# A change to a kernel

A Trainium2 kernel in raw Bass. Each change is traced through the code before it is run; then its result is given, and at the end why.

## The inputs

From the reference program:

~~~python
D_MODEL = 1024
BATCH = 1
SEQ = 2048
DEPTH = 1
DEC_BATCH = 8
DEC_SEQ = 4
PAST_LEN = 2048
PAGE_SIZE = 128
C_CONV = 512
CONV_W = 31
N_HEADS = 8
N_KV_HEADS = 4
HEAD_DIM = 64
Q_PER_KV = N_HEADS // N_KV_HEADS
ATTN_W = N_HEADS * HEAD_DIM
N_IDX_HEADS = 8
IDX_DIM = 64
TOPK_MAX = 256
Q_BLOCK = 128
N_GROUPS = 4
EXP_PER_GROUP = 8
N_EXPERTS = N_GROUPS * EXP_PER_GROUP
EXPERT_TOP_K = 2
D_EXPERT = 256
MOE_BLOCK = 128
DN_ALPHA = (2 * DEPTH) ** 0.25
DN_BETA = (8 * DEPTH) ** -0.25
LN_EPS = 1e-5
SPLIT_SIZES = (C_CONV, C_CONV, N_HEADS * HEAD_DIM, N_KV_HEADS * HEAD_DIM, N_KV_HEADS * HEAD_DIM,
               N_IDX_HEADS * IDX_DIM, IDX_DIM, N_IDX_HEADS, 2 * D_MODEL)
N_IN = sum(SPLIT_SIZES)
SPLIT_POINTS = tuple(np.cumsum(SPLIT_SIZES)[:-1].tolist())
kernel_name = 'hybrid_conformer_dsa_hmoe_step'
~~~

## The kernel

This version passes the check below. Parts that the changes do not touch are left out, as marked.

~~~python
from contextlib import ExitStack
import concourse.bass as bass
from concourse import mybir
F32 = mybir.dt.float32
I32 = mybir.dt.int32
ALU = mybir.AluOpType
ACT = mybir.ActivationFunctionType
AX = mybir.AxisListType
P = 128
D = 1024
KD = D // P
T = 2048
DB, DS = 8, 4
S = DB * DS
# ... lines 15 to 20 left out
NH, NKV, HD = 8, 4, 64
# ... lines 22 to 58 left out
    def sb(self, name, shape, dt=F32):
        return self.ctx.enter_context(self.nc.sbuf_tensor(self.tag + name, shape, dt))
# ... lines 61 to 126 left out
    for first, each, points, last in ((EARLY_AT, 2, ((0, 0), (0, 1), (1, 1)), NE_STEPS),
                                      (LATER_AT, 1, ((0, 0), (0, 1), (1, 0), (1, 1), (2, 0), (2, 1)), len(STEPS))):
# ... lines 129 to 166 left out
def front(nc, c, arena, early, edges, kT, kiT, later, wi_tok):
# ... lines 168 to 170 left out
    with Phase(nc, "p_") as ph:
# ... lines 172 to 231 left out
        turned, x_hi_done, x_kept, acc_full, acc_kept, w_hi_done, glu_done, conv_done = (
            ph.sem(n) for n in ("turned", "x_hi_done", "x_kept", "acc_full", "acc_kept", "w_hi_done", "glu_done", "conv_done"))
# ... lines 234 to 265 left out
        with ph.block() as block:
            @block.sync
            def _(sp):
                w_in = c.inp["w_in"][0].rearrange("(k p) n -> p k n", p=P)
                def weights(n):
# ... lines 271 to 410 left out
            def _(pe):
                def turn(half, j):
                    i = 2 * (8 * half + j)
                    n = rows_in(half, j)
                    pe.wait_ge(x_loaded[j], 16 * (half + 1 if j < 8 else 1))
                    if half and j == 0:
                        pe.wait_ge(scaled, 2)
                    for h in range(2):
                        if i + h >= 4:
                            pe.wait_ge(x_kept, i + h - 3)
                        for k in range(4):
                            f = (4 * h + k) * P
                            m = nc.tensor.transpose(turn_bank[(i + h) % 4][:, k * P:k * P + n], xt[0:n, j, f:f + P], c.ident[0:n, 0:n])
                        m.then_inc(turned, 1)
# ... lines 425 to 430 left out
                def product(n, tb, ks):
# ... lines 432 to 434 left out
                    if ks[0] == 0:
                        if n >= 2:
                            pe.wait_ge(acc_kept, chunks_before(n - 2) + min(tb, HALVES[BLOCKS[n - 2][1]][2] - 1) + 1)
                        if n in (0, NS):
                            pe.wait_ge(x_kept, 16 * half + 2 * min(-(-(tb + 1) * width // P), 8 + half))
                        if n == 1:
                            pe.wait_ge(vec_kept, 2)
                        if n in (NS, NS + 1) and tb == 2:
                            pe.wait_ge(x_kept, 2 * len(XT))
# ... lines 444 to 449 left out
                def history():
                    pe.wait_ge(h_loaded, 32)
                    pe.wait_ge(x_kept, 16)
# ... lines 453 to 474 left out
                def mean(q):
# ... lines 476 to 478 left out
                    if q == 0:
                        pe.wait_ge(x_kept, 16)
# ... lines 481 to 501 left out
                def early_weights(later):
                    if later:
                        pe.wait_ge(x_kept, 2 * len(XT))
# ... lines 505 to 568 left out
            def _(act):
                def turn(half, j):
                    i, n = 2 * (8 * half + j), rows_in(half, j)
                    for h in range(2):
                        act.wait_ge(turned, i + h + 1)
                        if half:
                            act.wait_ge(acc_full, chunks_before(NS - 1) + (1 if j < 4 else 2))
                        nc.scalar.copy(x_hi[:, 4 * h:4 * h + 4, j * P:j * P + n], turn_bank[(i + h) % 4].rearrange("p (k t) -> p k t", k=4)[:, :, 0:n]).then_inc(x_hi_done, 1)
# ... lines 577 to 595 left out
                def keep(t):
# ... lines 597 to 606 left out
                    nc.scalar.copy(ki_tok[0:n, t % 2, :], kw[0:n, 0:HD]).then_inc(t_kept, 1)
# ... lines 608 to 722 left out
            def _(dve):
                ch = Chain(dve, s_chain)
                def turn(half, j):
                    i, n = 2 * (8 * half + j), rows_in(half, j)
                    for h in range(2):
                        dve.wait_ge(x_hi_done, i + h + 1)
                        at = slice(j * P, j * P + n)
                        nc.vector.tensor_tensor(x_lo[:, 4 * h:4 * h + 4, at], turn_bank[(i + h) % 4].rearrange("p (k t) -> p k t", k=4)[:, :, 0:n],
                                                x_hi[:, 4 * h:4 * h + 4, at].bitcast(F32), ALU.subtract).then_inc(x_kept, 1)
                def tables():
# ... lines 733 to 947 left out
    def __init__(self, ph, n, rows=P):
        self.low, self.width, self.mid, self.count, self.step, self.high, self.top, self.need = (
            ph.sb(f"th_{x}", [rows, n]) for x in ("low", "width", "mid", "count", "step", "high", "top", "need"))
# ... lines 951 to 980 left out
PACE = [0, 0, 0, 8, 8, 8, 8, 8, 12, 12, 16, 14, 14, 12, 0, 0]
# ... lines 982 to 1003 left out
def background(g, i):
    t, part = g // 4, g % 4
    first, last = PACE[t] * part // 4, PACE[t] * (part + 1) // 4
# ... lines 1007 to 1020 left out
        turn, half = 0, 0
# ... lines 1022 to 1083 left out
def attend_prompt(nc, c, early, edges, kT, kiT, later, wi_tok):
    at = Counts()
    with Phase(nc, "q_") as ph:
# ... lines 1087 to 1107 left out
        step = ph.sb("step", [P, 2])
# ... lines 1109 to 1143 left out
        with ph.block() as block:
            @block.sync
            def _(sp):
                def load_qi(j):
                    last = len(cuts(seek_length(j - 2), 512)) - 1
                    sp.wait_ge(s_full[last % 2], at.dots[j - 2, 3, last][1])
                    sp.wait_ge(s_full[0], at.dots[j - 2, 3, last // 2 * 2][1])
# ... lines 1151 to 1155 left out
                for i, (first, last) in enumerate(V_CUTS):
                    sp.dma_start(v_tok[:, first:last, :], c.out["v_prompt"][0, 0, first * P:last * P].rearrange("(t p) h d -> p t (h d)", p=P)).then_inc(v_loaded[i], 16)
# ... lines 1158 to 1205 left out
                def turn(g, x):
                    t = g // 4
                    pe.wait_ge(exp_done, 2 * g + x + 1)
                    for a, b in cuts(blocks(t), 4):
                        n = at.turns[g, x, a // 4]
                        bank_free(n)
                        for k in range(a, b):
                            m = nc.tensor.transpose(ps_t[n % 3][:, (k - a) * P:(k - a + 1) * P], sm[:, g % 2, x, k * P:(k + 1) * P], c.ident[:])
                        m.then_inc(t_full, 1)
# ... lines 1215 to 1277 left out
            def _(act):
# ... lines 1279 to 1287 left out
                def keep_turned(g, x):
                    if g:
                        act.wait_ge(pv_done, 2 * g)
                    for a, b in cuts(blocks(g // 4), 4):
                        n = at.turns[g, x, a // 4]
                        act.wait_ge(t_full, n + 1)
                        nc.scalar.copy(pT[:, x, a:b, :], ps_t[n % 3][:, 0:(b - a) * P].rearrange("p (b q) -> p b q", q=P)).then_inc(t_kept, 1)
                def keep_raw(t):
# ... lines 1296 to 1298 left out
                    nc.scalar.copy(o_raw[:, t % 2], ps_o[:]).then_inc(o_kept, 1)
                def keep_out(t):
# ... lines 1301 to 1304 left out
                    nc.scalar.copy(oT_st[:, t % 2], ps_t[n % 3][:].rearrange("p (b q) -> p b q", q=P)).then_inc(t_kept, 1)
# ... lines 1306 to 1331 left out
                def keep_branch(i):
# ... lines 1333 to 1336 left out
                    nc.scalar.copy(conv_b[:, i % 2], ps_t[n % 3][:]).then_inc(t_kept, 1)
# ... lines 1338 to 1371 left out
            def _(dve):
# ... lines 1373 to 1483 left out
                for g in range(NSLOT):
                    t, nxt = g // 4, (g + 1) // 4
                    last, here = (dotted_in(g - 1) if g else None), dotted_in(g)
# ... lines 1487 to 1511 left out
            def _(pool):
# ... lines 1513 to 1559 left out
                for bp in range(2):
                    for x in range(2):
                        pool.indirect_dma_start(index_rows_of(c, bp)[:, x, :], None, c.inp["cache_kidx"][0].rearrange("n (a s) d -> (n a) (s d)", s=SLOTS),
                                                bass.IndirectOffsetOnAxis(ap=c.row_no[:, 2 * bp + x:2 * bp + x + 1], axis=0)).then_inc(c.kid_loaded[bp], 16)
# ... lines 1564 to 1578 left out
def gather_keys(pool, c, dst, u):
    g, t, b = key_unit(u)
    k_rows = c.inp["cache_k"][0].rearrange("n (a s) h d -> (n a) (s h d)", s=4)
    pool.indirect_dma_start(dst, None, k_rows, bass.IndirectOffsetOnAxis(ap=c.row4[:, t, b:b + 1], axis=0)).then_inc(c.k_loaded[u % KR], 16)
# ... lines 1583 to 1607 left out
NG, NE, EPG, F = 4, 32, 8, 256
NL = NG + NE
NTL = NT + 1
CT = 4
HB = P // CT
NHB = (2 * TT - NE) // HB + NE
NBLK = (NHB + CT - 1) // CT
# ... lines 1615 to 1659 left out
def prepare(nc, c, mem, y_s, room, branch_weights, first):
    with Phase(nc, "n_") as ph:
# ... lines 1662 to 1700 left out
        with ph.block() as block:
# ... lines 1702 to 1720 left out
            def _(pool):
                index_rows = c.inp["cache_kidx"][0].rearrange("n (a s) d -> (n a) (s d)", s=SLOTS)
                for bp in range(2, 4):
                    for x in range(2):
                        pool.indirect_dma_start(index_keys_of(bp)[:, x, :], None, index_rows,
                                                bass.IndirectOffsetOnAxis(ap=c.row_no[:, 2 * bp + x:2 * bp + x + 1], axis=0)).then_inc(c.kid_loaded[bp], 16)
# ... lines 1727 to 1745 left out
            def _(pe):
                def index_turn(k):
# ... lines 1748 to 1752 left out
                    for i in range(4):
                        at = (4 * m + i) * 2 * HD
                        last = nc.tensor.transpose(pI[k % 2][:, i * P:(i + 1) * P], index_keys_of(2 * g + b // 2)[:, b % 2, at:at + 2 * HD], c.ident[:])
                    last.then_inc(i_turned, 1)
# ... lines 1757 to 1792 left out
                def turn(u):
                    pe.wait_ge(k_loaded[u % KR], 16 * (u // KR + 1))
                    for gh in range(2):
                        e = 2 * u + gh
                        if e >= 5:
                            pe.wait_ge(kept[(e - 5) % 2], (e - 5) // 2 + 1)
                        elif e >= 3:
                            pe.wait_ge(i_kept[e - 3], 8)
                        for s in range(4):
                            k = s * 2 * P + gh * P
                            m = nc.tensor.transpose(ptk[e % 5][:, s * P:(s + 1) * P], kk[u % KR][:, k:k + P], c.ident[:])
                        m.then_inc(turned, 1)
# ... lines 1805 to 1849 left out
            def _(act):
                def index_keep(k):
                    g, b, m = index_place(k)
                    act.wait_ge(i_turned, k + 1)
                    nc.scalar.copy(index_turned(g)[:, b, m, :], pI[1][:]).then_inc(i_kept[1], 1)
# ... lines 1855 to 1861 left out
                def keep_sums(n):
                    act.wait_ge(sum_full, 4)
                    nc.scalar.copy(natural(n), pD[1][32 * n:32 * n + 32, :].rearrange("r (s p) -> r s p", s=4)).then_inc(sum_kept[1], 1)
                def keep(u):
# ... lines 1866 to 1871 left out
                    nc.scalar.copy(kT[:, j % 2, u % 4, 1, :], ptk[(2 * u + 1) % 5][:]).then_inc(kept[1], 1)
# ... lines 1873 to 1892 left out
            def _(dve):
# ... lines 1894 to 1917 left out
                def weights():
# ... lines 1919 to 1986 left out
def mix(nc, c, mem, y_s, room, wc, wa, branch_weights, first, logits, pk):
    NB = T // 512
    items = [ORDER[4 * b:4 * b + 4] if b < LAST_BLOCK else ORDER[4 * b:] for b in range(NB)]
    with Phase(nc, "x2_") as ph:
# ... lines 1991 to 2030 left out
        pX, pS = ph.ps("X", [P, 512]), ph.ps("S", [P, 512])
        o_weights, affine, made, x_loaded = (ph.sem(n) for n in ("o_weights", "affine", "made", "x_loaded"))
        x1_stored = [ph.sem(f"x1_stored{i}") for i in range(2)]
        ab_full, m_done, c_full, c_kept, var_ready, rstd_ready, x1_ready, x_full, x_kept, r_full, r_kept, s_chain = (
            ph.sem(n) for n in ("ab_full", "m_done", "c_full", "c_kept", "var_ready", "rstd_ready", "x1_ready", "x_full", "x_kept", "r_full", "r_kept",
# ... lines 2036 to 2059 left out
        with ph.block() as block:
            @block.sync
            def _(sp):
# ... lines 2063 to 2088 left out
                for b in range(NB):
                    for f in range(2, KD):
# ... lines 2091 to 2094 left out
                        if b == 0 and f == 3:
                            sp.dma_start(wo[:], w_out[:, NR:KD]).then_inc(o_weights, 16)
# ... lines 2097 to 2134 left out
            def _(pool):
                v_rows = c.inp["cache_v"][0].rearrange("n (a s) h d -> (n a) (s h d)", s=2)
                def values(k):
# ... lines 2138 to 2142 left out
                    for b in range(4):
                        pool.indirect_dma_start(vv[:, k % 2, b, :], None, v_rows,
                                                bass.IndirectOffsetOnAxis(ap=c.row8[:, i, 4 * g + b:4 * g + b + 1], axis=0)).then_inc(v_loaded[k % 2], 16)
# ... lines 2146 to 2161 left out
                nc.gpsimd.iota(pk.order[:], [[0, 1], [-1, NE]], base=NE, channel_multiplier=0, allow_small_or_imprecise_dtypes=True).then_inc(made, 1)
# ... lines 2163 to 2165 left out
                for b in range(NB):
                    for f in range(KD):
                        if b == 0 and f == NR:
# ... lines 2169 to 2171 left out
                            pool.dma_start(rb[:, NG:NL], c.inp["router_expert_b"].to_broadcast([P, NE])).then_inc(affine, 16)
# ... lines 2173 to 2193 left out
            def _(pe):
# ... lines 2195 to 2317 left out
                def turn(n, h):
                    r = rows_of(ORDER[n])
                    if h == 0:
                        pe.wait_ge(x1_ready, n + 1)
                        if n:
                            pe.wait_ge(r_kept, n)
                        if n == 8:
                            pe.wait_ge(mask_used, 7)
                    else:
                        pe.wait_ge(x_kept, 2 * n + (1 if turned_into(n, 1) is pX else 0))
                    for k in range(4):
                        m = nc.tensor.transpose(turned_into(n, h)[:, k * P:k * P + r], x1[0:r, n % 2, (4 * h + k) * P:(4 * h + k + 1) * P], c.ident[0:r, 0:r])
                    m.then_inc(x_full, 1)
                def route(n):
# ... lines 2332 to 2334 left out
                    pe.wait_ge(x_kept, 2 * n + 2)
# ... lines 2336 to 2373 left out
            def _(act):
                def sample(pos):
# ... lines 2376 to 2383 left out
                    if step_of(TURN_AT, (5, 5), pos):
# ... lines 2385 to 2388 left out
                        if t == 4:
                            nc.scalar.copy(pT[0:DS, SLOTS, :], pS[0:DS, 0:P]).then_inc(p_kept, 1)
                        else:
                            nc.scalar.copy(pT[:, 4 * t:4 * t + 4, :], pS[:].rearrange("p (s r) -> p s r", s=4)).then_inc(p_kept, 1)
                    if step_of(OT_AT, (1, 1), pos):
                        g = step_of(OT_AT, (1, 1), pos)[0]
                        act.wait_ge(so_turned, 2 * g + 2)
                        for x in range(2):
                            half = slice(x * HD, (x + 1) * HD)
                            src = pS[half, 0:P].rearrange("d (b k x q) -> d x k b q", b=4, k=CB, x=2)[:, x]
                            nc.scalar.copy(oT_s[half, :, 16 * g:16 * g + 16].rearrange("d k (b q) -> d k b q", b=4), src).then_inc(so_kept, 1)
                    if pos == GATES_AT:
                        act.wait_ge(gs_turned, 4)
                        nc.scalar.copy(gates_s, pB[0]).then_inc(gs_kept, 1)
                def round_weights(k):
                    if k == 0:
                        act.wait_ge(first.wo_loaded, 16)
                    nc.scalar.copy(wo_hi[:, k], wo_raw[:, k]).then_inc(wo_hi_done, 1)
                def round_up(b, f):
                    act.wait_ge(m_done, 8 * b + f + 1)
                    nc.scalar.copy(mT_hi[:, f], raw[:, f % 2]).then_inc(m_hi_done, 1)
                def keep(n, h):
# ... lines 2411 to 2414 left out
                    nc.scalar.copy(x1T[:, 4 * h:4 * h + 4, 0:r], turned_into(n, h).rearrange("p (k t) -> p k t", k=4)[:, :, 0:r]).then_inc(x_kept, 1)
# ... lines 2416 to 2438 left out
            def _(dve):
# ... lines 2440 to 2509 left out
                def logit(n):
# ... lines 2511 to 2513 left out
                    nc.vector.tensor_tensor(logits[0:r, t, :], pX[0:r, 0:NL], rb[0:r], ALU.add).then_inc(r_kept, 1)
# ... lines 2515 to 2591 left out
        self.oh = ph.sb("oh", [P, 2, NTL, NE], mybir.dt.bfloat16)
        self.tops = ph.sb("tops", [P, 2, NTL, 1])
        self.ex = ph.sb("ex", [P, NTL, NG])
# ... lines 2595 to 2619 left out
WS, WD, LAG, FIRST = 4, 5, 3, 2
# ... lines 2621 to 2625 left out
class Weights:
    def __init__(self, ph):
# ... lines 2628 to 2630 left out
        self.d_loaded = [ph.sem(f"d_loaded{a}") for a in range(WD)]
        self.rows = ph.sb("rows", [P, 2, D])
# ... lines 2633 to 2639 left out
def gather_pair(pool, c, w, place, t):
    n = min(P, TT - t * P)
    for a in range(2):
        pool.indirect_dma_start(pair_of(w, t)[0:n, a, :], None, c.yb, bass.IndirectOffsetOnAxis(ap=place[0:n, a, t:t + 1], axis=0)).then_inc(w.ye_loaded[t % YS], 16)
def gather_first_rows(pool, c, w, first_tok):
    pool.indirect_dma_start(w.rows[:, 0, :], None, c.x1, bass.IndirectOffsetOnAxis(ap=first_tok[:, 0:1], axis=0)).then_inc(w.x_loaded[0], 16)
def gather_quarters(pool, c, w, slot_quarter, j):
    quarters = c.x1.rearrange("t (r d) -> (t r) d", r=CT)
    for x in range(CT):
        pool.indirect_dma_start(w.rows[:, j % 2, x * QD:(x + 1) * QD], None, quarters,
                                bass.IndirectOffsetOnAxis(ap=slot_quarter[:, x, j:j + 1], axis=0)).then_inc(w.x_loaded[j % 2], 16)
def load_residual(q, c, last, t):
    n = min(P, TT - t * P)
    q.dma_start(last.z[t][0:n, :], c.x1[t * P:t * P + n, :]).then_inc(last.loaded[t], 16)
def load_gate_up(q, c, w, e, slot):
    for g, name in enumerate(("w_gate", "w_up")):
        src = c.inp[name][0].rearrange("e (p k) f -> p e (k f)", k=KD)
        q.dma_start(w.gu[:, bass.ds(slot, 1), g].rearrange("p a k f -> p a (k f)"), src[:, bass.ds(e, 1)]).then_inc(w.gu_loaded[slot], 16)
def load_down(q, c, w, e, slot):
    src = c.inp["w_down"][0].rearrange("e (k p) d -> p e k d", k=2)
    q.dma_start(w.d[:, bass.ds(slot, 1)], src[:, bass.ds(e, 1)]).then_inc(w.d_loaded[slot], 16)
def route(nc, c, logits, pk, gate, place, slots, tables, last, w):
    expert_of, groups_before = tables
    first_tok, slot_quarter = slots
    BF16 = mybir.dt.bfloat16
    with Phase(nc, "r_") as ph:
# ... lines 2666 to 2695 left out
        with ph.block() as block:
# ... lines 2697 to 2722 left out
            def _(act):
# ... lines 2724 to 2726 left out
                nc.scalar.activation(pk.ex[:], pk.ex[:], ACT.Exp).then_inc(e_done, 1)
                nc.scalar.activation(ratio[:], ratio[:], ACT.Exp).then_inc(e_done, 1)
            @block.tensor
            def _(pe):
# ... lines 2731 to 2734 left out
                nc.tensor.matmul(last_sum[:, 0:NE], ones[:], flat[:, 512:512 + NE], start=True, stop=True).then_inc(sums_full, 1)
                pe.wait_ge(below_made, 2)
                nc.tensor.matmul(last_rank[:, 0:NE], below[:], flat[:, 512:512 + NE], start=True, stop=True).then_inc(rank_full, 1)
                nc.tensor.matmul(first_rank[:], below[:], flat[:, 0:512], start=True, stop=False)
                for t in range(NT - 1):
                    m = nc.tensor.matmul(first_rank[:, (t + 1) * NE:NT * NE].rearrange("p (t e) -> p t e", e=NE), ones[:],
                                         both[:, t:t + 1, :].to_broadcast([P, NT - 1 - t, NE]), start=False, stop=(t == NT - 2))
# ... lines 2742 to 2754 left out
                for x in range(CT):
                    m = nc.tensor.matmul(pquarter[:, x * NBLK:(x + 1) * NBLK], pick_tile[:, x].rearrange("p r s -> p (r s)"), slotf, start=True, stop=True)
                m.then_inc(quarters_full, 1)
            @block.vector
            def _(dve):
                ch = Chain(dve, s_chain)
                for stage in range(3):
                    pick(ch, nc, logits, pk, wk, NT - 1, NT, stage)
                ch.link(nc.vector.tensor_tensor(both[:], pk.oh[:, 0], pk.oh[:, 1], ALU.add))
# ... lines 2764 to 2766 left out
                ch.link(nc.vector.tensor_tensor(ratio[:], pk.tops[:, 1], pk.tops[:, 0], ALU.subtract))
                dve.sem_inc(e_ready, 1)
                dve.wait_ge(sums_full, 2)
                ch.link(nc.vector.tensor_reduce(cnt, all_sum[:].rearrange("p (t e) -> p e t", e=NE), AX.X, ALU.add))
                ch.link(nc.vector.tensor_tensor(cnt, cnt, last_sum[:, 0:NE], ALU.add))
# ... lines 2772 to 2781 left out
                nc.vector.tensor_scalar(exc[:], exc[:], float(NE - 1), None, ALU.min).then_inc(exc_ready, 1)
# ... lines 2783 to 2787 left out
                ch.mark(nc.vector.tensor_copy(expert_of[:], pe_row[0:1, 0:2 * ROWB]))
                dve.wait_ge(rank_full, 2)
                first = start.rearrange("p (a e) -> p a e", a=1)
                ch.mark(nc.vector.tensor_tensor(rank[:, 0:NT], first_rank[:].rearrange("p (t e) -> p t e", e=NE), first.to_broadcast([P, NT, NE]), ALU.add))
                ch.link(nc.vector.tensor_tensor(rank[:, NT], last_rank[:, 0:NE], cnt, ALU.add))
                ch.link(nc.vector.tensor_tensor(rank[:, NT], rank[:, NT], last_sum[:, 0:NE], ALU.subtract))
                ch.link(nc.vector.tensor_tensor(rank[:, NT], rank[:, NT], start, ALU.add))
                for a in range(2):
                    ch.mark(nc.vector.tensor_tensor(el[:, a], pk.oh[:, a], rank[:], ALU.mult))
                ch.sync()
                ch.link(nc.vector.tensor_reduce(placef.rearrange("p a t -> p (a t)"), el[:].rearrange("p a t e -> p (a t) e"), AX.X, ALU.add))
                ch.link(nc.vector.tensor_copy(place[:], placef))
                ch.mark(nc.vector.tensor_scalar(cut[:, :, 0], place[:], P - 1, None, ALU.bitwise_and))
                ch.link(nc.vector.tensor_scalar(cut[:, :, 1], place[:], 7, None, ALU.logical_shift_right))
# ... lines 2802 to 2812 left out
                ch.link(nc.vector.tensor_reduce(gsum[:], pk.ex[:], AX.X, ALU.add))
                ch.link(nc.vector.tensor_scalar(ratio1[:], ratio[:], 1.0, None, ALU.add))
                ch.link(nc.vector.tensor_tensor(gsum[:], gsum[:], ratio1[:], ALU.mult))
                ch.link(nc.vector.reciprocal(gate[:, 0], gsum[:, :, 0]))
                ch.link(nc.vector.tensor_tensor(gate[:, 1], gate[:, 0], ratio[:, :, 0], ALU.mult))
                dve.wait_ge(slots_full, 1)
                nc.vector.tensor_scalar(first_tok[:], pslot[:, 0:1], float(MIDDLE), None, ALU.add).then_inc(slots_known, 1)
                nc.vector.tensor_copy(slotf, pslot[:, 0:NBLK]).then_inc(slots_kept, 1)
                dve.wait_ge(tiles_made, 2 * CT)
# ... lines 2822 to 2832 stand in the diff
        d_own = ph.sb("d_own", [P, 2, D])
        wide = 2 * KD * F
        hT = [c.shared[:, wide:wide + P], c.early[:, 4 * D:4 * D + P]]
        gu_of = [None] + [m.rearrange("p (g k f) -> p g k f", g=2, k=KD) for m in (c.shared[:, 0:wide], c.late[:, 0:wide], c.late[:, wide:2 * wide])]
        d_of = [None] + [c.early[:, i * 2 * D:(i + 1) * 2 * D].rearrange("p (k d) -> p k d", k=2) for i in range(2)] + [d_own]
        pX = [ph.ps(f"X{i}", [P, 512]) for i in range(2)]
        pG = [ph.ps(f"G{i}", [P, 512]) for i in range(2)]
        pH = [ph.ps(f"H{k}", [P, 512]) for k in range(2)]
        pY = ph.ps("Y", [P, 2, 512])
        x_turned, x_kept, gu_full, sg_done, h_done, h_turned, h_kept, y_full, seen, seen_pool, gu_landed, d_landed = (
            ph.sem(n) for n in ("x_turned", "x_kept", "gu_full", "sg_done", "h_done", "h_turned", "h_kept", "y_full", "seen", "seen_pool", "gu_landed", "d_landed"))
        y_kept = ph.sem("y_kept")
        gu_kept, d_kept = ([None] + [ph.sem(f"{n}{x}") for x in range(1, CT)] for n in ("gu_kept", "d_kept"))
        CH = KD // 2
        rounds = (NBLK - 3) // 2
        def tile_of(x):
            return slice(x * HB, (x + 1) * HB)
        def part(k):
            return slice(k * P, (k + 1) * P)
        with ph.block() as block:
            @block.sync
            def _(sp):
                def groups_of(e):
                    return sp.value_load(groups_before[0:1, e:e + 1], min_val=1, max_val=NBLK)
                def next_down(e):
                    sp.wait_ge(y_full, groups_of(e) * 2 * CT + 2 * CT)
                    load_down(sp, c, w, e + WD, e % WD)
# ... lines 2860 to 2863 left out
                for j in range(SURE, NBLK):
                    sp.dma_start(c.yb[j * P:j * P + P, :], c.x1[0:P, :]).then_inc(w.y_filled, 16)
                for e in range(NE - WS):
                    sp.wait_ge(gu_full, groups_of(e) * CT + CT)
                    load_gate_up(sp, c, w, e + WS, e % WS)
                    if e >= LAG:
                        next_down(e - LAG)
                for e in range(NE - WS - LAG, NE - WD):
                    next_down(e)
                for q in range(LAG):
# ... lines 2874 to 2880 stand in the diff
                for t in range(2 * LAG, NEXT):
                    load_residual(sp, c, last, t)
# ... lines 2883 to 2889 stand in the diff
                pool.wait_ge(w.y_stored[0], (live + 1) // 2 * 16 + 16)
                pool.wait_ge(w.y_stored[1], live // 2 * 16 + 16)
                pool.sem_inc(seen_pool, 1)
                for t in range(YEARLY):
                    if t % 2 == 0:
                        pool.wait_ge(gu_full, done[t // 2] * CT + CT)
                        pool.sem_inc(seen_pool, 1)
                    gather_pair(pool, c, w, place, t)
            @block.tensor
            def _(pe):
                pe.sem_inc(gu_full, CT)
                pe.sem_inc(y_full, 2 * CT)
                def turn_first():
                    pe.wait_ge(w.x_loaded[0], 16)
                    for h in range(2):
                        for k in range(4):
# ... lines 2906 to 2912 stand in the diff
                        if k == 0:
                            pe.wait_ge(gu_landed, j + 1)
                        for x in range(CT):
# ... lines 2916 to 2922 stand in the diff
                def turn_hidden(j, k):
                    pe.wait_ge(h_done, 2 * j + (k + 5))
                    pe.wait_ge(h_kept, 2 * j + (k + 1))
                    nc.tensor.transpose(pH[k][:, 0:P], hh[:, part(k)], c.ident[:]).then_inc(h_turned, 1)
                def down(j, e):
                    pe.wait_ge(d_landed, j + 1)
                    for x in range(1, CT):
                        pe.wait_ge(d_kept[x], j + 1)
                    for k in range(2):
                        pe.wait_ge(h_kept, 2 * j + (k + 3))
                        for h in range(2):
# ... lines 2934 to 2936 left out
                            for x in range(CT):
                                cols = slice(h * 512, (h + 1) * 512)
                                weights = d_of[x][:, k, cols] if x else w.d[:, bass.ds(e % WD, 1), k, cols].rearrange("p a f -> p (a f)")
                                m = nc.tensor.matmul(pY[tile_of(x), h, :], hT[k][:, tile_of(x)], weights, start=(k == 0), stop=(k == 1))
                                if k == 1:
                                    m.then_inc(y_full, 1)
                def first_of_group(j):
# ... lines 2944 to 2952 stand in the diff
                with pe.Fori(0, rounds) as i:
                    step(2 * i + 1, 1)
                    step(2 * i + 2, 0)
                for s in range(2 * rounds + 1, NBLK):
                    step(s, s % 2)
                for k in range(2):
                    turn_hidden(NBLK - 1, k)
                down(NBLK - 1, first_of_group(NBLK - 1))
            @block.scalar
            def _(act):
                act.sem_inc(y_kept, 1)
                for b in range(2):
                    act.sem_inc(w.y_stored[b], 16)
                for slot in range(WS):
                    act.sem_inc(w.gu_loaded[slot], 32)
                for slot in range(WD):
                    act.sem_inc(w.d_loaded[slot], 16)
# ... lines 2970 to 2978 stand in the diff
                        act.wait_ge(w.gu_loaded[slot], (e + (WS - slot)) // WS * 32 + 32)
                    act.sem_inc(gu_landed, 1)
# ... lines 2981 to 2992 stand in the diff
                    nc.scalar.activation(sg[:], pG[b][:, 0:F], ACT.Silu).then_inc(sg_done, 1)
                def keep_y(i, b, j):
                    act.wait_ge(w.y_stored[b], 16 * i + 16)
                    act.wait_ge(y_full, 2 * CT * j + 4 * CT)
                    nc.scalar.copy(y[:, b, :], pY[:].rearrange("p h d -> p (h d)")).then_inc(y_kept, 1)
                def store(b, j):
# ... lines 2999 to 3020 stand in the diff
                act.wait_ge(w.y_filled, 16 * (NBLK - SURE))
                with act.Fori(SURE // 2, rounds) as i:
                    step(2 * i + 1, 1, i)
                    step(2 * i + 2, 0, i)
                for s in range(2 * rounds + 1, NBLK):
                    step(s, s % 2, (s - 1) // 2, s + 1 < NBLK)
                keep_y((NBLK - 1) // 2, (NBLK - 1) % 2, NBLK - 1)
                store((NBLK - 1) % 2, NBLK - 1)
            @block.vector
            def _(dve):
                dve.sem_inc(h_done, 4)
                dve.sem_inc(h_kept, 2)
                def middle_of(j):
                    return [None] + [dve.value_load(expert_of[0:1, bass.ds(CT * j + x, 1)], min_val=0, max_val=NE - 1) for x in range(1, CT - 1)]
                def gated(b, j, k):
# ... lines 3036 to 3038 left out
                    nc.vector.tensor_tensor(hh[:, at], sg[:, at], pG[b][:, F + k * P:F + (k + 1) * P], ALU.mult).then_inc(h_done, 1)
                def keep_hidden(j, k):
                    dve.wait_ge(h_turned, 2 * j + (k + 1))
                    dve.wait_ge(y_full, 2 * CT * j + 2 * CT)
                    nc.vector.tensor_copy(hT[k], pH[k][:, 0:P]).then_inc(h_kept, 1)
                def copy_gate_up(j, e):
                    dve.wait_ge(gu_landed, j + 1)
                    for q in range(CH):
                        for x in range(1, CT - 1):
                            nc.vector.tensor_copy(gu_of[x][:, :, 2 * q:2 * q + 2, :].rearrange("p g k f -> p g (k f)"),
# ... lines 3049 to 3089 stand in the diff
    rows = [min(P, TT - t * P) for t in range(NTL)]
    H = D // 2
    with Phase(nc, "o_") as ph:
        squares = ph.sb("squares", [P, D], mybir.dt.bfloat16)
        diag = ph.sb("diag", [P, ZS, 2, P])
        total, mean, var, eps = ph.sb("total", [P, NTL]), ph.sb("mean", [P, NTL]), ph.sb("var", [P, NTL]), ph.sb("eps", [P, 1])
# ... lines 3096 to 3099 left out
        def z(t):
            return last.z[t]
        gain, bias = w.rows[:, 0, :], w.rows[:, 1, :]
        with ph.block() as block:
            @block.sync
            def _(sp):
                for t, n in enumerate(rows):
                    if t + NEXT < NTL:
                        load_residual(sp, c, last, t + NEXT)
# ... lines 3109 to 3155 left out
            def _(pool):
                for t in range(YEARLY, YA):
                    gather_pair(pool, c, w, place, t)
                nc.gpsimd.memset(eps[:], -0.5).then_inc(made, 1)
                pool.wait_ge(made, 1)
                for t, n in enumerate(rows):
# ... lines 3162 to 3166 left out
                    if t + YA < NTL:
                        if t + YA >= YS:
                            pool.wait_ge(z_full, 2 * (t + YA - YS) + 2)
                        gather_pair(pool, c, w, place, t + YA)
            @block.vector
            def _(dve):
                def sum_up(t):
                    n = rows[t]
                    dve.wait_ge(last.loaded[t], 16)
# ... lines 3176 to 3207 left out
def build(nc, inp, out, upto=99, skip=()):
# ... lines 3209 to 3215 left out
    c.yb = nc.dram_tensor("yb", (NBLK * P, D), F32).ap()
# ... lines 3217 to 3219 left out
    with Phase(nc, "g_") as g:
# ... lines 3221 to 3240 left out
        with Phase(nc, "b_") as ph:
            logits = ph.sb("logits", [P, NTL, NL])
            gate = ph.sb("gate", [P, 2, NTL])
            place = ph.sb("place", [P, 2, NTL], I32)
            pk = Picks(ph)
            with Phase(nc, "y_") as ph2:
# ... lines 3247 to 3255 left out
                if upto >= 7:
                    mix(nc, c, mem, y_s, room, wc, wa, branch_weights, first, logits, pk)
            with Phase(nc, "l_") as ph3:
                last = Ctx()
                tables = [ph3.sb(n, [1, k], I32) for n, k in (("expert_of", CT * NBLK), ("groups_before", NE))]
                slots = first_tok, slot_quarter = ph3.sb("first_tok", [P, 1], I32), ph3.sb("slot_quarter", [P, CT, NBLK], I32)
                last.loaded = [ph3.sem(f"loaded{t}") for t in range(NTL)]
                w = Weights(ph3)
                last.z = ([w.d[:, (LATE + i // 2) % WD, i % 2] for i in range(2 * LAG)] + [c.late[:, i * D:(i + 1) * D] for i in range(8)]
                          + [c.shared[:, i * D:(i + 1) * D] for i in range(2)] + [w.d[:, (LATE + LAG) % WD, 0]])
# ... lines 3266 to 3272 stand in the diff
    import numpy as _np
    import concourse.bacc as _bacc
    from concourse import mybir as _mybir
    from concourse.bass_utils import run_bass_kernel_spmd as _run
    nc = _bacc.Bacc("TRN2", target_bir_lowering=False, num_devices=1)
    arrays, inp = {}, {}
# ... lines 3279 to 3286 left out
~~~

## The check

Each version is built for the chip and then run in the instruction-level simulator with its race detector on. The run must end, and the outputs must be finite and agree with the reference within bounds. A version can fail by a data race, a semaphore race, a deadlock, NaN or inf, wrong values, a read of memory that it has not written, or a refusal by the build. The simulator fills memory that was never written with NaN and refuses most reads of bytes that still belong to an earlier tile.

## Change 1, to the kernel above

~~~diff
--- before.py
+++ after.py
@@ -2822,11 +2822,14 @@
                 dve.wait_ge(quarters_full, 1)
                 nc.vector.tensor_scalar(slot_quarter[:].rearrange("p x j -> p (x j)"), pquarter[:, 0:CT * NBLK], float(CT), quarter_of,
                                         ALU.mult, ALU.add).then_inc(quarters_known, 1)
-def experts(nc, c, slot_quarter, tables, place, last, w):
+def experts(nc, c, slot_quarter, tables, place, last, w, logits, pk):
     expert_of, groups_before = tables
     with Phase(nc, "e_") as ph:
         xg = w.rows
-        xT = ph.sb("xT", [P, KD, P])
+        xT_own = ph.sb("xT", [P, KD, P])
+        xT_rest = [m.rearrange("p (k t) -> p k t", k=KD // 2) for m in (logits[:].rearrange("p t n -> p (t n)")[:, 0:512],
+                                                                       pk.oh[:].rearrange("p a t e -> p (a t e)")[:, 0:1024].bitcast(F32))]
+        xT = [[xT_own[:, 0:4], xT_own[:, 4:8]], xT_rest]
         sg = ph.sb("sg", [P, F])
         hh = ph.sb("hh", [P, F])
         y = ph.sb("y", [P, 2, D])
@@ -2874,7 +2877,7 @@
                     sp.wait_ge(y_full, groups_of(LATE + q) * 2 * CT + 2 * CT)
                     for t in range(2 * q, 2 * q + 2):
                         load_residual(sp, c, last, t)
-                sp.wait_ge(x_kept, NBLK + 1)
+                sp.wait_ge(x_kept, 2 * NBLK)
                 sp.dma_start(w.rows[:, 0, :], c.inp["ln2_g"].to_broadcast([P, D])).then_inc(w.affine_loaded, 16)
                 sp.dma_start(w.rows[:, 1, :], c.inp["ln2_b"].to_broadcast([P, D])).then_inc(w.affine_loaded, 16)
                 sp.wait_ge(gu_full, CT * NBLK + CT)
@@ -2883,7 +2886,7 @@
             @block.gpsimd
             def _(pool):
                 for j in range(2, NBLK):
-                    pool.wait_ge(x_kept, j)
+                    pool.wait_ge(x_kept, 2 * j - 2)
                     gather_quarters(pool, c, w, slot_quarter, j)
                 live = pool.value_load(groups_before[0:1, NE - 1:NE], min_val=1, max_val=NBLK)
                 done = [pool.value_load(groups_before[0:1, NE - WS + slot:NE - WS + slot + 1], min_val=1, max_val=NBLK) for slot in range(WS - 1)]
@@ -2906,7 +2909,7 @@
                             m = nc.tensor.transpose(pX[h][:, part(k)], xg[:, 0, 4 * h + k:D:KD], c.ident[:])
                         m.then_inc(x_turned, 1)
                 def up(slot, j, e):
-                    pe.wait_ge(x_kept, j + 2)
+                    pe.wait_ge(x_kept, 2 * j + 2)
                     pe.wait_ge(h_done, 2 * j + 2)
                     pe.sem_inc(seen, 1)
                     for k in range(KD):
@@ -2916,7 +2919,7 @@
                             if x and k % 2 == 0:
                                 pe.wait_ge(gu_kept[x], CH * j + (k // 2 + 1))
                             weights = gu_of[x][:, :, k, :] if x else w.gu[:, bass.ds(e % WS, 1), :, k, :].rearrange("p a g f -> p (a g) f")
-                            m = nc.tensor.matmul(pG[slot][tile_of(x), :].rearrange("p (g f) -> p g f", g=2), xT[:, k, tile_of(x)], weights,
+                            m = nc.tensor.matmul(pG[slot][tile_of(x), :].rearrange("p (g f) -> p g f", g=2), xT[slot][k // 4][:, k % 4, tile_of(x)], weights,
                                                  start=(k == 0), stop=(k == KD - 1))
                             if k == KD - 1:
                                 m.then_inc(gu_full, 1)
@@ -2944,9 +2947,9 @@
                     return pe.value_load(expert_of[0:1, bass.ds(CT * j, 1)], min_val=0, max_val=NE - 1)
                 def step(s, b):
                     e, earlier = first_of_group(s), first_of_group(s - 1)
-                    up(b, s, e)
                     for k in range(2):
                         turn_hidden(s - 1, k)
+                    up(b, s, e)
                     down(s - 1, earlier)
                 turn_first()
                 up(0, 0, first_of_group(0))
@@ -2970,9 +2973,9 @@
                 def keep_first():
                     for h in range(2):
                         act.wait_ge(x_turned, h + 1)
-                        nc.scalar.copy(xT[:, 4 * h:4 * h + 4, :], pX[h][:].rearrange("p (k t) -> p k t", k=4)).then_inc(x_kept, 1)
-                def last_of(j):
-                    return act.value_load(expert_of[0:1, bass.ds(CT * j + CT - 1, 1)], min_val=0, max_val=NE - 1)
+                        nc.scalar.copy(xT[0][h], pX[h][:].rearrange("p (k t) -> p k t", k=4)).then_inc(x_kept, 1)
+                def last_of(j, x=CT - 1):
+                    return act.value_load(expert_of[0:1, bass.ds(CT * j + x, 1)], min_val=0, max_val=NE - 1)
                 def copy_gate_up(e):
                     x = CT - 1
                     for slot in range(WS):
@@ -2981,12 +2984,12 @@
                     for q in range(CH):
                         nc.scalar.copy(gu_of[x][:, :, 2 * q:2 * q + 2, :].rearrange("p g k f -> p g (k f)"),
                                        w.gu[:, bass.ds(e % WS, 1), :, 2 * q:2 * q + 2, :].rearrange("p a g k f -> p (a g) (k f)")).then_inc(gu_kept[x], 1)
-                def copy_down(e):
-                    x = CT - 1
+                def copy_down(e, earlier):
                     for slot in range(WD):
                         act.wait_ge(w.d_loaded[slot], (e + (WD - slot)) // WD * 16 + 16)
                     act.sem_inc(d_landed, 1)
-                    nc.scalar.copy(d_of[x].rearrange("p k d -> p (k d)"), w.d[:, bass.ds(e % WD, 1)].rearrange("p a k d -> p (a k d)")).then_inc(d_kept[x], 1)
+                    for x, ex in ((CT - 2, earlier), (CT - 1, e)):
+                        nc.scalar.copy(d_of[x].rearrange("p k d -> p (k d)"), w.d[:, bass.ds(ex % WD, 1)].rearrange("p a k d -> p (a k d)")).then_inc(d_kept[x], 1)
                 def silu(b, j):
                     act.wait_ge(gu_full, CT * j + 2 * CT)
                     act.wait_ge(h_done, 2 * j + 4)
@@ -2999,22 +3002,22 @@
                     act.wait_ge(y_kept, j + 2)
                     act.dma_start(c.yb[bass.ds(j * P, P), :], y[:, b, :]).then_inc(w.y_stored[b], 16)
                 def step(s, b, i, more=True):
-                    e = last_of(s)
+                    e, earlier = last_of(s), last_of(s, CT - 2)
                     if more:
                         after = last_of(s + 1)
                     silu(b, s)
                     if more:
                         copy_gate_up(after)
                     keep_y(i, 1 - b, s - 1)
-                    copy_down(e)
                     store(1 - b, s - 1)
+                    copy_down(e, earlier)
                 nc.scalar.activation(sg[:, 0:1], c.ident[:, 0:1], ACT.Silu)
-                e, after = last_of(0), last_of(1)
+                e, earlier, after = last_of(0), last_of(0, CT - 2), last_of(1)
                 keep_first()
                 copy_gate_up(e)
                 silu(0, 0)
                 copy_gate_up(after)
-                copy_down(e)
+                copy_down(e, earlier)
                 with act.Fori(0, SURE // 2) as i:
                     step(2 * i + 1, 1, i)
                     step(2 * i + 2, 0, i)
@@ -3049,41 +3052,46 @@
                                                   w.gu[:, bass.ds(e[x] % WS, 1), :, 2 * q:2 * q + 2, :].rearrange("p a g k f -> p (a g) (k f)")).then_inc(gu_kept[x], 1)
                 def copy_down(j, e):
                     dve.wait_ge(d_landed, j + 1)
-                    for x in range(1, CT - 1):
+                    for x in range(1, CT - 2):
                         nc.vector.tensor_copy(d_of[x].rearrange("p k d -> p (k d)"), w.d[:, bass.ds(e[x] % WD, 1)].rearrange("p a k d -> p (a k d)")).then_inc(d_kept[x], 1)
                 def turn(slot, landed, j):
-                    dve.wait_ge(gu_full, CT * j + CT)
+                    if j is None:
+                        dve.wait_ge(x_kept, 2)
+                    else:
+                        dve.wait_ge(gu_full, CT * j)
                     dve.wait_ge(w.x_loaded[slot], landed)
-                    nc.vector.transpose(xT[:].rearrange("p k (x s) -> p k x s", x=CT),
-                                        xg[:, slot, :].rearrange("p (x f k) -> p k x f", x=CT, k=KD)).then_inc(x_kept, 1)
+                    rows = xg[:, slot, :].rearrange("p (x f k) -> p k x f", x=CT, k=KD)
+                    for h in range(2):
+                        nc.vector.transpose(xT[slot][h].rearrange("p k (x s) -> p k x s", x=CT), rows[:, 4 * h:4 * h + 4]).then_inc(x_kept, 1)
                 def step(s, b, landed, more=True):
                     e = middle_of(s)
                     if more:
                         after = middle_of(s + 1)
-                    for k in range(2):
-                        keep_hidden(s - 1, k)
-                    if more:
-                        turn(1 - b, landed, s + 1)
                     for k in range(2):
                         gated(b, s, k)
                     if more:
                         copy_gate_up(s + 1, after)
                     dve.wait_ge(y_full, 2 * CT * s + 2 * CT)
                     copy_down(s, e)
+                    for k in range(2):
+                        keep_hidden(s, k)
+                    if landed is not None:
+                        turn(b, landed, s + 2)
                 e, after = middle_of(0), middle_of(1)
                 copy_gate_up(0, e)
-                turn(1, 16 * CT, 1)
+                turn(1, 16 * CT, None)
                 for k in range(2):
                     gated(0, 0, k)
                 copy_gate_up(1, after)
                 copy_down(0, e)
+                for k in range(2):
+                    keep_hidden(0, k)
+                turn(0, 16 + 16 * CT, 2)
                 with dve.Fori(0, rounds) as i:
-                    step(2 * i + 1, 1, 16 * CT * i + (16 + 16 * CT))
-                    step(2 * i + 2, 0, 16 * CT * i + 2 * 16 * CT)
+                    step(2 * i + 1, 1, 16 * CT * i + 2 * 16 * CT)
+                    step(2 * i + 2, 0, 16 * CT * i + (16 + 2 * 16 * CT))
                 for s in range(2 * rounds + 1, NBLK):
-                    step(s, s % 2, 16 * CT * ((s + 1) // 2) + (16 if s % 2 else 16 * CT), s + 1 < NBLK)
-                for k in range(2):
-                    keep_hidden(NBLK - 1, k)
+                    step(s, s % 2, 16 * CT * ((s + 2) // 2) + (16 * CT if s % 2 else 16) if s + 2 < NBLK else None, s + 1 < NBLK)
 ZS = 3
 STORES = [16 * ((NBLK + 1 - b) // 2) + 16 for b in range(2)]
 def combine(nc, c, gate, place, last, w):
@@ -3266,7 +3274,7 @@
                 if upto >= 8:
                     route(nc, c, logits, pk, gate, place, slots, tables, last, w)
                 if upto >= 9:
-                    experts(nc, c, slot_quarter, tables, place, last, w)
+                    experts(nc, c, slot_quarter, tables, place, last, w, logits, pk)
                 if upto >= 10:
                     combine(nc, c, gate, place, last, w)
 def kernel(**inputs):
~~~

### Trace

1. The hunks, in order.
- a. `experts` takes `logits, pk`. `xT` becomes two slots of two halves: slot 0 is `xT_own`, slot 1 is 512 columns of `logits` and 1024 bf16 columns of `pk.oh` viewed as F32.
- b. SP waits `x_kept` at `2 * NBLK` before overwriting `w.rows`.
- c. Pool waits `x_kept` at `2 * j - 2` before `gather_quarters`.
- d. `up` waits `x_kept` at `2 * j + 2`.
- e. The matmul reads `xT[slot][k // 4][:, k % 4, tile_of(x)]`.
- f. PE `step` puts `turn_hidden(s - 1, k)` before `up(b, s, e)`.
- g. `keep_first` writes `xT[0][h]`; `last_of` takes `x`.
- h. ACT `copy_down` fills `d_of[2]` and `d_of[3]`.
- i. ACT `step` puts `store` before `copy_down`.
- j. DVE `copy_down` keeps x = 1 only; `turn` becomes two transposes with new waits; `keep_hidden` and `turn` move to the end of `step`; `landed` changes.
- k. `build` passes the new arguments.

2. Constants and views. TT is not printed; T + S = 2080 with NTL = 17 fits `first_rank` holding 512 = NT·NE columns. Then NHB = (4160 − 32)//32 + 32 = 161, NBLK = 41, rounds = 19. The loops run steps 1..38 and the tail runs 39 and 40. `logits` has 17·36 = 612 fp32 columns, so 512 fit. `pk.oh` has 2·17·32 = 1088 bf16 columns; 1024 are 2048 bytes at offset 0, that is 512 fp32. Both rearrange to [P, 4, 128]. No SBUF is added. `combine` takes neither `logits` nor `pk`, and the last printed readers are in `route`, the phase before. The end-of-block lines of `Phase` are left out.

3. Who writes slot 1 before it is read? `turn(1, 16 * CT, None)` writes both halves whole, 128 partitions by 512 columns, and `up(1, 1)` waits `x_kept` ≥ 4. The transposes are SBUF to SBUF in fp32 on VectorE, in 32×32 blocks, which the Trainium skill page "VectorE: DVE Perf Modes" gives as the reach of this instruction; s = 128/4 = 32 and f = 1024/(4·8) = 32 agree.

4. `x_kept` count. ACT gives 1 and 2 in `keep_first`. Can DVE increments mix with those? `dve.wait_ge(x_kept, 2)` precedes the first DVE transpose, so the values 1 and 2 come from ACT alone. Block 1 gives 3, 4, block 2 gives 5, 6, block j ends at 2j + 2, which is the wait in `up`. Turns are issued for blocks 1, 2 (prologue), 3..40 (steps 1..38); steps 39 and 40 get `landed = None` since 41 < 41 is false. The total is 2 + 80 = 82 = `2 * NBLK`, so SP is released after the last read of `xg`.

5. Pool. The gather of block j overwrites `w.rows[:, j % 2]`, last read for block j − 2, which ends at 2(j − 2) + 2 = 2j − 2. For j = 2 the wait is 2: the ACT copies follow `x_turned`, hence the PE reads of `xg[:, 0]`. For j = 40 the wait is 78, the end of block 38. Each wait covers both halves.

6. `landed`. Slot 0 holds 16 from the first rows plus 64 per even block; slot 1 holds 64 per odd block. Block 2 needs 80 = `16 + 16 * CT`. Trip i = 0: block 3 needs 128, formula 128; block 4 needs 144, formula 16 + 128. Trip i = 9: block 21 needs 704 = 576 + 128. Trip i = 18: block 39 needs 1280 = 1152 + 128; block 40 needs 1296 = 1152 + 144. The next gather on a slot waits for that turn, so no later increments fill the count.

7. Overwrite of `xT[slot]` by block j while `up(j - 2)` reads it? `gu_full` starts at 4 and `up(m)` ends at 4m + 8, so `up(j - 2)` ends at 4j, and the wait is `gu_full >= CT * j`. For j = 2 that is 8, the end of `up(0)`; for j = 40, 160. The Trainium skill page "TensorE: Matmul & The Clock Gate" states that matmuls finish in program order, so the k = 7 increments cover the earlier reads.

8. New order, first trips, tested for a cycle. PE: `up(0)` needs `gu_kept` 4, given by both `copy_gate_up` for block 0. `turn_hidden(0, k)` needs `h_done` 5, 6, from `gated(0, 0, k)` after `silu(0, 0)`; `h_kept` ≥ 1, 2 is preset. DVE then runs `copy_gate_up(1)` (`gu_landed` 2, from ACT), `copy_down(0)` (`d_landed` 1), `keep_hidden(0)` (`h_turned` 1, 2; `y_full` 8 preset). PE `up(1)` needs block 1 and `gu_kept` 5..8, all issued earlier. `down(0)` needs `d_kept` 1 on x = 1, 2, 3 and `h_kept` 3, 4: present. In step s, DVE waits `y_full` ≥ 8s + 8, the end of `down(s - 1)`, which needs only work of DVE step s − 1 and ACT step s − 1. `keep_hidden(s)` needs `turn_hidden(s)`, which needs `gated(s)`, earlier on DVE. `turn(s + 2)` needs a gather released in step s − 2. At the end, step 40 supplies `keep_hidden(40)` for the final `down`. Every wait points backwards.

9. Buffers under the new order. `pH[k]`: `turn_hidden(j, k)` waits `h_kept` ≥ 2j + k + 1, and `keep_hidden(j - 1, k)` reaches 2 + 2(j − 1) + k + 1, the same value. `hT`: `keep_hidden(s)` waits `y_full` ≥ 8s + 8. `gu_of`: ACT copies after `silu(s)` waited for `gu_full` ≥ 4s + 8, and `gu_landed` passes this on to DVE. `hh`: `gated(s)` overwrites what `turn_hidden(s - 1)` read. The waits inside `gated` are left out. On printed lines, `keep_hidden(s - 1, k)` with its `h_turned` waits still stands earlier in DVE order, at the end of step s − 1, and `turn_hidden(s - 1)` now also precedes `up(s)`. `pG[slot]`: `h_done` ≥ 2j + 2 is unchanged and `turn_hidden(s - 1)` adds ≥ 2s + 4.

10. `d_of[2]` moved to ACT. `keep_y(i, 1 - b, s - 1)` waits `y_full` ≥ 8(s − 1) + 16 = 8s + 8 before `copy_down`, so `down(s - 1)` has finished reading. `earlier = last_of(s, CT - 2)` is index 4s + 2, the old `e[2]`. `d_kept[2]` rises once per block, now from ACT alone, and `down` waits j + 1. The source slot `ex % WD` is covered by the `d_loaded` waits that formerly covered DVE through `d_landed`. Its reload in `next_down` waits on `y_full`, which follows `d_kept[2]`. `store` still follows `keep_y` with `y_kept` ≥ j + 2. ACT now holds three loaded values per step; the register budget is not printed, and the Trainium skill does not say.

11. Weighing. Steps 4 to 10 close every count, reuse and cycle on printed lines. The riskiest new access is the transpose of block s + 2 into `xT[b]`, closed by `dve.wait_ge(gu_full, CT * j)`, with `dve.wait_ge(x_kept, 2)` closing the shared semaphore. What remains open is a build refusal over the bitcast view or the extra registers, and the unprinted waits of `gated`. The forecast is a pass.

Verdict before the run: it passes the check (chance of passing: 80 in 100).

### Result

The version passed the check. It also gave the right result on a Trainium2 chip.

## Why change 1 passed

A near version failed with a semaphore race:

~~~text
SemaphoreRace: DVE (I-26921) increments semaphore 170:e_x_kept from 2 to 3 and is not ordered after Pool (I-23899)'s wait for it >= 2, which can be met by Activation (I-25523) (incremented it to 1), Activation (I-25525) (incremented it to 2) and also by Activation (I-25523) (incremented it to 1) and this update: on hardware the wait may pass after either.
~~~

From that version to this one:

~~~diff
--- before.py
+++ after.py
@@ -3056,5 +3056,7 @@
                         nc.vector.tensor_copy(d_of[x].rearrange("p k d -> p (k d)"), w.d[:, bass.ds(e[x] % WD, 1)].rearrange("p a k d -> p (a k d)")).then_inc(d_kept[x], 1)
                 def turn(slot, landed, j):
-                    if j is not None:
+                    if j is None:
+                        dve.wait_ge(x_kept, 2)
+                    else:
                         dve.wait_ge(gu_full, CT * j)
                     dve.wait_ge(w.x_loaded[slot], landed)
~~~

The change makes `x_kept` count two per block and has DVE transpose block 1 into slot 1 of `xT` early. That semaphore has two producers: ACT raises it twice in `keep_first`, DVE twice in every `turn`. Pool's first gather, j = 2, waits `pool.wait_ge(x_kept, 2 * j - 2)`, value 2, and overwrites `w.rows[:, 0]`, which `turn_first` reads on PE. The value 2 is meant to stand for ACT's two increments, which follow `x_turned` and hence those reads.

In the near version `turn(1, 16 * CT, None)` waited on `w.x_loaded` alone. The message names the outcome: DVE's increment (I-26921) is unordered with Pool's wait for 2 (I-23899), which ACT's first copy (I-25523) plus that increment can meet without the second (I-25525). The message reports this ambiguous wait, not a data race. On printed lines DVE's `turn` already follows `gu_landed` ≥ 1, which ACT raises after its wait for `x_turned` ≥ 2, and `up(0)` reads `xT[0][1]` only after waits on `gu_kept[3]`, raised by ACT copies issued after `keep_first`. But `act.sem_inc(gu_landed, 1)` is not attached to the second copy, so it does not order DVE's increment after that copy's. `dve.wait_ge(x_kept, 2)` holds DVE until both ACT copies are counted.

The rule comes from the message: an increment that a wait does not count, but that can meet it in place of one that it counts, must be ordered after that wait or after the increments that it counts. In the kernel before the change, `turn(1, 16 * CT, 1)` waited for `gu_full` ≥ 4·1 + 4 = 8, the end of `up(0)`, which itself followed both ACT increments.

The trace in hindsight. Step 4 decided it: it asked whether DVE increments could mix with ACT's 1 and 2, and closed the question with `dve.wait_ge(x_kept, 2)`, the wait the near version lacked. Steps 4 to 7 recount correctly (82, 78, 704, 1280, 1296, 160). Step 2 inferred TT = 2080, hence NBLK = 41, and rested on the left-out end of `Phase`; step 8 rested on the left-out waits of `gated` and `down`, step 9 on those of `gated`. The pass settles the doubts of steps 10 and 11: the build took the bitcast view and the third loaded value, and the detector reported nothing around `gated`.

To carry over. When a change loosens or removes the wait in front of the first increment by a second engine on a shared counting semaphore, list every wait on the low values and check that the second engine's increment is ordered after each such wait or after the first engine's increments that it means.
